# A change to a kernel

A Trainium2 kernel in raw Bass. Each change is traced through the code before it is run; then its result is given, and at the end why.

## The inputs

From the reference program:

~~~python
D_MODEL = 1024
BATCH = 1
SEQ = 256
DEPTH = 2
GRID_W = 64
CTX_LEN = 256
ATTN_HEADS = 4
ATTN_HEAD_DIM = 64
ATTN_V_DIM = 2 * ATTN_HEAD_DIM
ATTN_WIDTH = ATTN_HEADS * ATTN_V_DIM
QK_WIDTH = ATTN_HEADS * 2 * ATTN_HEAD_DIM
POOL_WINDOWS = (2, 4, 8, 16)
POOL_WIDTH = D_MODEL // 4
POOL_GROUP = POOL_WIDTH // len(POOL_WINDOWS)
CONV_WIDTH = D_MODEL // 4
CONV_KERNEL = 31
CONV_PAD = CONV_KERNEL // 2
MIX_WIDTH = ATTN_WIDTH + POOL_WIDTH + CONV_WIDTH
IN_WIDTH = 2 * QK_WIDTH + ATTN_WIDTH + POOL_WIDTH + 2 * CONV_WIDTH
SPLITS = (QK_WIDTH, 2 * QK_WIDTH, 2 * QK_WIDTH + ATTN_WIDTH,
          2 * QK_WIDTH + ATTN_WIDTH + POOL_WIDTH,
          2 * QK_WIDTH + ATTN_WIDTH + POOL_WIDTH + CONV_WIDTH)
FFN_HIDDEN = ((8 * D_MODEL + 3 * 256 - 1) // (3 * 256)) * 256
ROPE_THETA = 10000.0
EPS = 1e-6
BLOCK_Q = 128
HEAD_DIM = 64
MLA_HEADS = D_MODEL // 2 // HEAD_DIM
MLA_NOPE = 64
MLA_ROPE = 32
MLA_QK = MLA_NOPE + MLA_ROPE
MLA_V = HEAD_DIM
Q_BLOCK = 128
def setup_inputs(seed=0):
    out = dict(first_inputs(seed))
    for name, value in second_inputs(seed + 1).items():
        if name != "x":
            out[name + "_2"] = value
    return out
def setup_inputs(seed=0):
    import zlib
    import numpy as np
    out = dict(_drawn_inputs(seed))
    spreads = {}
    factors = {'norm1_g': 6.968,
     'q_norm_g': 8.0,
     'k_norm_g': 8.0,
     'lambda_q1': 4.4,
     'lambda_k1': 7.047,
     'subln_g': 7.154,
     'pool_scale': 8.0,
     'conv_dw_b': 8.0,
     'conv_ln_g': 8.0,
     'conv_ln_b': 8.0,
     'norm2_g': 5.604,
     'attn_norm_2': 6.51,
     'g_cq_2': 8.0,
     'g_ckv_2': 8.0,
     'g_mla_q_2': 8.0,
     'g_mla_k_2': 8.0,
     'g_dil_q_2': 8.0,
     'g_dil_k_2': 8.0,
     'ffn_norm_2': 2.938,
     'conv_b_2': 6.028,
     'lambda_q2': 8.0}
    for name, (base, spread) in spreads.items():
        noise = np.random.default_rng([zlib.crc32(name.encode()), seed]).standard_normal(out[name].shape)
        drawn = base * np.exp(spread * noise) if base else spread * noise
        out[name] = __import__('jax').numpy.asarray(drawn.astype(out[name].dtype))
    for name, factor in factors.items():
        out[name] = (out[name] * factor).astype(out[name].dtype)
    return out
~~~

## The kernel

This version passes the check below. Parts that the changes do not touch are left out, as marked.

~~~python
import math
from contextlib import ExitStack
import numpy as np
import concourse.bass as bass
from concourse import mybir
F32 = mybir.dt.float32
F32R = mybir.dt.float32r
I32 = mybir.dt.int32
ACT = mybir.ActivationFunctionType
ALU = mybir.AluOpType
AXX = mybir.AxisListType.X
P = 128
T = 256
# ... lines 14 to 55 left out
def shape_constants():
# ... lines 57 to 73 left out
    sq = np.concatenate([c[k] for k in ("ident", "ones", "bones", "swap1", "swap2")], axis=1)
# ... lines 75 to 77 left out
    ang = np.concatenate([row[:, None] * inv, col[:, None] * inv], axis=1).astype(np.float32)
# ... lines 79 to 86 left out
    b1 = np.concatenate([cs, sn, rc.reshape(P, 2 * T)], axis=1)
    rel = np.arange(512) - 255
    n = np.abs(rel)
    large = 8 + (np.log(np.maximum(n, 1).astype(np.float32) / np.float32(8))
                 / np.float32(math.log(1024 / 8)) * np.float32(8)).astype(np.int32)
    large = np.minimum(large, 15)
    bucket = (rel > 0) * 16 + np.where(n < 8, n, large)
# ... lines 94 to 100 stand in the diff
    def __init__(self, sem, val):
        self.sem, self.val = sem, val
class Buf:
    def __init__(self, t):
        self.t, self.free = t, []
class Bufs:
    def __init__(self, tensors):
# ... lines 108 to 111 left out
    def give(self, b, *freed_by):
        b.free = list(freed_by)
        self.avail.append(b)
def flat(events):
    out = []
    for e in events:
        if isinstance(e, (list, tuple)):
            out += flat(e)
        elif e is not None:
            out.append(e)
    return out
# ... lines 123 to 126 left out
class Memory:
    def __init__(self, nc, banks):
# ... lines 129 to 137 left out
        def area(off):
# ... lines 139 to 144 left out
            put.end = lambda: c[0]
# ... lines 146 to 156 left out
        for i in range(2 * NSPLIT):
            align(0)
            w, name = ((self.wh, "wh"), (self.wl, "wl"))[i % 2]
            w.append(sb(f"{name}{i // 2}", [P, SLOT], F32R))
# ... lines 161 to 186 left out
        e_off = ra.end()
        self.E1 = [(ra(f"e0_{i}", [P, 512]), ra(f"e1_{i}", [P, 512])) for i in range(2)]
        self.aT1 = ra("aT1", [P, 4, T])
        assert ra.end() <= b1_off
# ... lines 191 to 196 left out
        rb = area(b1_off)
        self.rope1 = rb("rope1", [P, 4, T])
        self.cosx, self.sinx, self.rcnt = self.rope1[:, 0, :], self.rope1[:, 1, :], self.rope1[:, 2:4, :]
        self.poolw = rb("poolw", [P, 4, P])
        self.upad = {s: rb(f"upad{s}", [P, 2, 286]) for s in "xc"}
        self.ppad = {s: rb(f"ppad{s}", [P, 2, 272]) for s in "xc"}
        self.pa, self.pb = rb("pa", [P, 2, 272]), rb("pb", [P, 2, 272])
        rb2 = area(b1_off)
        self.bias = rb2("bias", [P, 8, 512])
# ... lines 206 to 216 left out
        assert r2.end() <= b1_off
        rx = area(ctx_off)
        self.E2 = [rx(f"e2_{i}", [P, 512]) for i in range(2)]
        self.E2.append(area(mod_off)("e2_2", [P, 512]))
        self.pT2.insert(0, rx("pT2_0", [P, 2, T]))
        self.ropeC, self.ropeS = rx("ropeC", [96, T]), rx("ropeS", [96, T])
        assert max(rb.end(), rb2.end()) <= nc.sbuf_usable_end
# ... lines 224 to 231 left out
class Plan:
    def __init__(self, M, pieces):
        self.M, self.pieces = M, pieces
        self.order, self.record, self.count = [], [], {}
        self.banks, self.tmps, self.stats = Bufs(M.banks), Bufs(M.tmp), Bufs(M.st)
# ... lines 237 to 242 left out
        self.info, self.before = {}, {}
    def ev(self, sem, by=1):
        self.count[sem] = self.count.get(sem, 0) + by
        return Ev(sem, self.count[sem])
    def step(self, name, **data):
        self.order.append((name, {k: as_now(v) for k, v in data.items()}))
    def dma(self, upto):
        while self.n_dma < min(upto, len(self.pieces)):
# ... lines 251 to 256 left out
            self.step("piece", r=r, row=row, ne=ne, free=self.raw_free[r], t=t)
# ... lines 258 to 365 left out
def plan_program(M, pieces):
    p = Plan(M, pieces)
    ev, step, banks, tmps, stats, take = p.ev, p.step, p.banks, p.tmps, p.stats, p.take
# ... lines 369 to 371 left out
        for _ in range(min(n, len(bg))):
            bg.pop(0)()
    class Norm:
# ... lines 375 to 377 left out
        def add(self, pair, ready, single=False):
# ... lines 379 to 467 left out
    for n, dst, src, t in ((2, M.xT["c"][:, :, :], "ctxT", t_x["c"]), (8, M.xT["x"][:, :, :], "xT", t_x["x"]),
                           (10, M.lamv[:, :, :, :], "lams", t_lam),
                           (11, M.rope1[:, :, :].rearrange("p a t -> p (a t)"), "cb1", t_b1),
                           (12, M.poolw[:, :, :], "poolw", t_pw)):
# ... lines 472 to 502 left out
        for _ in range(n):
# ... lines 504 to 514 left out
    def heads_norm(b, tok, gain, nfeat, blk, swap, tables, out, out_free, np_=P):
# ... lines 516 to 611 left out
        elif part[0] in "qk":
# ... lines 613 to 632 left out
        t, t_d = ev("mm"), [ev("cdev"), ev("cdev")]
# ... lines 634 to 652 left out
    def attention1(l, streams):
# ... lines 654 to 658 left out
        def scores(u):
            s, h, qt = units[u]
# ... lines 661 to 678 left out
        def weights(u):
            nk = nk_of[units[u][0]]
            d, t_e = state[u]
            t_w = [ev("awt") for _ in range(4)]
# ... lines 683 to 685 left out
        def turned(u):
            s, _, qt = units[u]
# ... lines 688 to 791 left out
    def ffn_down(name, l, s, hid_toks, gate, gate_tok, ready, with_norm, store=None, unscaled=None):
# ... lines 793 to 817 left out
    def ffn1(l, s, toks, fill=None):
        hid_toks, late = [], []
        for i in range(11):
# ... lines 821 to 837 left out
            def parts(i=i, y=y, m=m):
                t = (ev("hid_hi"), ev("hid_lo"))
                step("hidsplit", i=i, y=y, ready=m, t=t,
                     free=flat([region_free, kv_free, q_free["x"], q_free["c"], pc_free["x"], pc_free["c"]]))
                tmps.give(y, *t)
                hid_toks.extend([t, t])
            late.append(parts)
# ... lines 845 to 848 left out
    def lambdas():
        lsum = stats.get()
        t_p, t_s, t_e, t_l = ev("lam"), ev("lam"), ev("lamexp"), [ev("lam") for _ in range(6)]
        step("lambdas", lsum=lsum, free=lsum.free, t_lam=t_lam, t_p=t_p, t_s=t_s, t_e=t_e, t_l=t_l)
        t_lamr.append(t_l[-1])
        stats.give(lsum, t_l[-1])
# ... lines 855 to 870 left out
        for _ in gen:
# ... lines 872 to 877 left out
    def finish_conv(l, s):
        pump(len(bg))
        two.append(conv_post(l, s))
# ... lines 881 to 888 left out
    for pr in range(4):
        n["c"].add(pr, t_x["c"])
# ... lines 891 to 894 left out
    for pr in range(4):
        n["x"].add(pr, t_x["x"])
# ... lines 897 to 903 left out
    before_x.append(lambdas)
# ... lines 905 to 935 left out
    behind.append(lambda: finish_ffn_in("x"))
# ... lines 937 to 940 left out
    for s in "cx":
        hd = ffn1(0, s, ht[s], ffn_step)
        nn, t = ffn_down("dn1", 0, s, hd, mvec(0, s, 5), t_mod[(0, 2)], [], True)
        behind.append(lambda s=s, nn=nn, t=t: finish_layer(s, nn, t))
# ... lines 945 to 959 left out
        for name in names.split():
            portion[name]()
        next(at, None)
    weave(at)
    weave(out)
    mod_fill(8, (2, 0, 0))
    mod_flush()
# ... lines 967 to 973 stand in the diff
                     t_ps=ev("ld_pos", 16))
# ... lines 975 to 1000 stand in the diff
    def store(ch, ts):
        if ch < 3:
            step("store", blocks=(2 * ch, 2 * ch + 2), ready=ts, t=ev("out", 16))
        else:
            step("store", blocks=(6, 7), ready=ts[0], t=ev("out", 16))
            step("store", blocks=(7, 8), ready=ts[1], t=ev("out_end", 16))
    E2, pT2, qs_free = Bufs(M.E2), [Buf(t) for t in M.pT2], []
    s = "x"
    for l in range(2):
# ... lines 1010 to 1014 left out
        def dil_piece(j):
            if j < 4:
# ... lines 1017 to 1023 left out
                pending.append(fin)
# ... lines 1025 to 1040 left out
        def lora_norm():
# ... lines 1042 to 1045 left out
            step("lora1", l=l, bk=(ba, bb, bc), tk=(ta, tb, tc), sq3=sq3, sq_free=[q.free for q in sq3], xg=xg,
                 xg_free=xg.free, a3=a3, kq=kq, kq_free=[q.free for q in kq], k_sq=k_sq, z=z, k_g=k_g)
            kq_use.extend([t] for t in k_sq)
            def rest():
                nq, nkv, br, rq, rk = banks.get(), banks.get(), banks.get(), None, None
                tq, tkv, t_sw = ev("mm"), ev("mm"), ev("mm")
                bfree = flat([nq.free, nkv.free, br.free])
# ... lines 1053 to 1061 left out
                for c in range(5):
                    u = tmps.get()
                    us.append((u, u.free))
                    t_us.append(ev("lu"))
                    c_toks.append((ev("c_hi"), ev("c_lo")))
# ... lines 1067 to 1085 left out
                krr.append(t_kr[2])
            pending.append(rest)
        q_toks, k_toks, v_toks, qs_toks = [], [], [], []
        uq = []
        def queries(j):
# ... lines 1091 to 1096 left out
            pending.append(lambda: q_toks.append(rest()))
        def latent_norm(u, b, tok):
# ... lines 1099 to 1103 left out
            def rest():
                s_, r, y = banks.get(), banks.get(), tmps.get()
                t_s, t_r, t_ln, t_rs, t_d = ev("mm"), ev("mm"), ev("ln"), ev("rs"), [ev("rope") for _ in range(3)]
                step("qn2", u=u, s=s_, s_free=s_.free, r=r, r_free=r.free, sq=sq, t_sq=t_sq, xg=xg, t_xg=t_xg, y=y,
                     y_free=y.free, t_tab=list(t_rope), out_free=flat([rf, qs_free]), t_s=t_s, t_r=t_r, t_ln=t_ln,
# ... lines 1109 to 1114 left out
                qs_toks.append(t_rs)
                return t_d[2]
            return rest
        def mla_values(f):
            for j in range(2):
# ... lines 1120 to 1123 left out
                v_toks.append(x)
        def k_part(hp, f):
# ... lines 1126 to 1128 left out
            def rest():
                nb, r = banks.get(), tmps.get()
                tn, t_l, t_r, o1, o2 = ev("mm"), ev("ln"), ev("rs"), ev("k2"), ev("k2")
                step("mla_k2", l=l, hp=hp, b=b, sq=sq, x=x, nb=nb, nb_free=nb.free, r=r, r_free=r.free,
                     t_krr=krr[0], tn=tn, t_l=t_l, t_r=t_r, o1=o1, o2=o2, rf=rf)
# ... lines 1134 to 1136 left out
                banks.give(nb, t_l)
                banks.give(b, o1)
                tmps.give(r, o2)
                k_toks.append(o2)
            pending.append(rest)
# ... lines 1142 to 1144 left out
        def heads():
# ... lines 1146 to 1154 left out
            def exps(h):
# ... lines 1156 to 1159 left out
                step("exp2", mla=mla, h=h % 8, b=b, t=t, d=d, d_free=d.free, E=E, e_free=flat([E.free, b1_free]),
                     t_bias=list(t_bias), t_b=t_b, t_qs=qs_toks[h % 8 // 2] if mla else None, t_m=t_m, t_e=t_e)
# ... lines 1162 to 1165 left out
            def weights(h):
                d, E, x = st_[h]
                t_w = [ev("awt") for _ in range(3)]
                step("wt2", d=d, E=E, x=x, t_w=t_w)
                stats.give(d, t_w[2])
                st_[h] = (E, t_w[2])
            def turned(h):
# ... lines 1173 to 1175 left out
                step("turn2", E=E, r=r, b=b, free=b.free, pT=pT, pT_free=flat([pT.free, b1_free]), t=t, x=x)
# ... lines 1177 to 1204 left out
        def dil_out(ch, i):
# ... lines 1206 to 1208 left out
            bk.append([(P * (2 * i + j), P, T * j, b) for j in range(2)])
# ... lines 1210 to 1212 left out
        def lat_keys(hp):
            if hp == 0:
                ukv.append(take(("ukv", l), look=False))
# ... lines 1216 to 1218 left out
        def lat_out(ch, i):
# ... lines 1220 to 1227 left out
            nrm.add(2 * ch + i, ts, single=(ch, i) == (1, 1))
# ... lines 1229 to 1251 left out
        hid_free = flat([rf, t2])
        hid_toks, late = [], []
        for i in range(11):
            res = []
            for g in range(2):
# ... lines 1257 to 1261 left out
                res.append((y, t_c[-1]))
                if late:
                    late.pop()()
            def gated(i=i, res=res):
                (yg, tg), (yu, tu) = res
                sg, m, t = ev("silu"), ev("gate"), (ev("hid_hi"), ev("hid_lo"))
                step("gate2", i=i, yg=yg, tg=tg, yu=yu, tu=tu, sg=sg, m=m, free=hid_free, t=t)
                if i == 10:
                    step("log_set")
                tmps.give(yg, m)
                tmps.give(yu, *t)
                hid_toks.extend([t, t])
            late.append(gated)
        late.pop()()
        hfree["x"] = [tk]
        n, t = ffn_down("dn2", l, "x", hid_toks, None, None, [], l == 0, store if l == 1 else None,
                        (M.V(("an", 1)), H["c"], hfree["c"]) if l == 0 else None)
    step("end", t=[Ev("out", p.count["out"]), Ev("out_end", 16), Ev("tscr", 16)])
    return p
class Engine:
    def __init__(self, eng, sems, done):
        self.eng, self.sems, self.done, self.seen = eng, sems, done, {}
    def wait_ge(self, *events):
        for e in flat(events):
            if self.seen.get(e.sem, 0) < e.val:
                self.eng.wait_ge(self.sems[e.sem], e.val)
                self.seen[e.sem] = e.val
    def inc(self, event, by=1):
        self.done[event.sem] = self.done.get(event.sem, 0) + by
        assert self.done[event.sem] == event.val, event.sem
        return self.sems[event.sem], by
def walk(plan, parts):
    for name, data in plan.order:
        if name in parts:
            parts[name](**data)
def tensor_program(pe, on, M, plan):
# ... lines 1298 to 1334 left out
    def mm(out, lhsT, rhs, start, stop):
        return pe.matmul(out, lhsT, rhs, start=start, stop=stop, skip_group_check=True)
    def init(t_cst, **_):
# ... lines 1338 to 1373 left out
    def poolproj(l, s, b, free, ready, t, t_pw=None, **_):
        on.wait_ge(ready, free, Ev("ld_poolw", 16))
# ... lines 1376 to 1388 left out
    def sc1(s, h, qt, L, sc, free, ready, ts, **_):
        on.wait_ge(ready)
        for c in range(2):
            on.wait_ge(free[c])
            mm(sc[c].t[:, 0:L], M.qT1[s][64 * c:64 * c + 64, h, qt * P:qt * P + P], M.kT1[64 * c:64 * c + 64, h, 0:L],
# ... lines 1394 to 1399 left out
    def val1(h, nk, ready, o, free, t, **_):
        on.wait_ge(ready, free)
        for k in range(nk):
            ins = mm(o.t[:, 0:T], M.v1[:, k, P * h:P * h + P], M.aT1[:, k, :], k == 0, k == nk - 1)
        ins.then_inc(*on.inc(t))
    def sub1(sq, a, n, n_free, t, **_):
        on.wait_ge(a, n_free)
# ... lines 1407 to 1413 stand in the diff
        mm(nq.t[:, 0:T], M.ones, s1.t[:, 0:T], True, False)
        mm(nq.t[:, 0:T], M.ones, s1.t[:, T:2 * T], False, False)
        mm(nq.t[:, 0:T], M.ones, s2.t[:, 0:T], False, True).then_inc(*on.inc(tq))
        mm(nkv.t[:, 0:T], M.ones, s2.t[:, T:2 * T], True, False)
        mm(nkv.t[:, 0:T], M.ones, s3.t[:, 0:T], False, True).then_inc(*on.inc(tkv))
        on.wait_ge(z, k_g)
        mm(br.t[0:96, 0:T], M.swap2[0:96, 0:96], xg.t[0:96, 0:T], True, True).then_inc(*on.inc(t_sw))
# ... lines 1421 to 1449 left out
    def sc2(mla, u, bs, free, ready, ts, **_):
        on.wait_ge(ready, free[0])
        for n in range(4):
            qt, i = (n % 2, n // 2) if mla else (n // 2, n % 2)
            o, sl, p0 = bs[i].t[:, T * qt:T * qt + T], slice(qt * P, qt * P + P), 64 * i
            on.wait_ge(free[i])
            if mla:
                ins = mm(o, M.q2[:, 2 * u + i, sl], M.k2[:, 2 * u + i, :], qt == 0, True)
            else:
                ins = mm(o, M.qd[p0:p0 + 64, u, sl], M.kd[p0:p0 + 64, u, :], qt == 0, True)
            if qt:
                ins.then_inc(*on.inc(ts[i]))
    def turn2(E, r, b, free, t, **_):
        on.wait_ge(r, free)
        for kt in range(2):
            for qt in range(2):
                ins = pe.transpose(b.t[:, T * kt + P * qt:T * kt + P * qt + P],
                                   E.t[:, T * qt + P * kt:T * qt + P * kt + P], M.ident)
# ... lines 1468 to 1476 left out
    walk(plan, {"init": init, "gemm": gemm, "gemm_tok": gemm_tok, "nroot": nroot, "mod": mod, "modend": modend,
                "hn2": hn2, "qn2": qn2, "poolproj": poolproj, "conv1": conv1, "conv2": conv2, "sc1": sc1, "turn1": turn1,
                "val1": val1, "sub1": sub1, "tables": tables, "lora2": lora2, "mla_v": mla_v,
                "mla_k1": mla_k1, "mla_k2": mla_k2, "sc2": sc2, "turn2": turn2, "val2": val2})
def scalar_program(act, on, M, plan, io):
# ... lines 1482 to 1487 left out
    def fn(out, in_, func, scale=1.0, bias=0.0, accum=None):
        if func in (ACT.Ln, ACT.Exp):
            log_set()
        elif func not in (ACT.Copy, ACT.Identity, ACT.Square):
            table[0] = func
        if accum is None:
            return act.activation(out, in_, func, bias=bias, scale=scale)
        return act.activation(out, in_, func, bias=bias, scale=scale, accum_out=accum)
    def rsqrt(r, src, n, scale, t_ln, t_rs):
        np_ = src.shape[0]
        fn(r.t[0:np_, 0:n], src, ACT.Ln, scale=scale, bias=M.vcol("eps", 0, 0, np_)).then_inc(*on.inc(t_ln))
        on.wait_ge(t_ln)
        fn(r.t[0:np_, 0:n], r.t[0:np_, 0:n], ACT.Exp, scale=-0.5).then_inc(*on.inc(t_rs))
    def init(t_vec, t_cst, t_c, t_cs, z, **_):
        act.dma_start(M.craw[:, :, :], io["cvec"]).then_inc(*on.inc(t_c, 16))
        act.dma_start(M.cst[:, :], io["csq"]).then_inc(*on.inc(t_cst, 16))
        act.dma_start(M.vec[:, :], io["vecs"]).then_inc(*on.inc(t_vec, 16))
# ... lines 1505 to 1524 left out
    def nfin(first, us, t_us, toks, shift, out, free, **_):
        for i, t_u in enumerate(t_us):
# ... lines 1527 to 1530 left out
            else:
                fn(out[0][:, c, :], u, ACT.Identity, bias=shift[:, c:c + 1]).then_inc(*on.inc(toks[i][0]))
# ... lines 1533 to 1548 left out
    def qn2(u, s, out_free, t_s, t_ln, t_rs, **_):
        on.wait_ge(t_s, out_free)
        c = M.qs[:, 4 * u:4 * u + 4]
        fn(c, s.t[:, 0:4], ACT.Ln, bias=M.vcol("eps96")).then_inc(*on.inc(t_ln))
# ... lines 1553 to 1574 left out
    def conv3(l, s, t_n, t_x):
        on.wait_ge(t_n)
        for j in range(2):
            y = M.pc[s][:, 2 + j, :]
            fn(y, y, ACT.Silu, scale=M.vcol(("clng", l), j), bias=M.vcol(("clnb", l), j)).then_inc(*on.inc(t_x[j]))
# ... lines 1580 to 1606 left out
    def hidsplit(i, y, ready, free, t, **_):
# ... lines 1608 to 1613 left out
    def tables(t_d, t_sin, **_):
        for i, dst in enumerate((M.ropeS, M.ropeC)):
            on.wait_ge(t_d[9 + 8 * i])
            fn(dst[:, :], dst[:, :], ACT.Sin).then_inc(*on.inc(t_sin[i]))
    def lora1(l, bk, tk, sq3, sq_free, xg, xg_free, a3, kq, kq_free, k_sq, z, k_g, **_):
# ... lines 1619 to 1647 left out
    def exp2(mla, h, b, d, E, e_free, t_m, t_e, **_):
        src = b.t if mla else E.t
        on.wait_ge(t_m, e_free)
        for qt in range(2):
            scale = M.qs[:, 2 * h + qt:2 * h + qt + 1] if mla else 1.0
            fn(E.t[:, T * qt:T * qt + T], src[:, T * qt:T * qt + T], ACT.Exp, scale=scale, bias=d.t[:, 2 + qt:3 + qt],
               accum=d.t[:, 4 + qt:5 + qt]).then_inc(*on.inc(t_e[qt]))
# ... lines 1655 to 1660 left out
    def tconv(l, i, g, b, tk, y, free, t_a, **_):
        on.wait_ge(tk, free)
        c = 22 * g + 2 * i
        for j in range(2):
            fn(y.t[:, j * T:j * T + T], b.t[:, j * T:j * T + T], ACT.Identity, scale=M.vcol(("cw", l), 44 + c + j),
               bias=M.vcol(("cb", l), c + j)).then_inc(*on.inc(t_a[j]))
    def gate2(i, yg, tg, yu, sg, m, free, t, **_):
# ... lines 1668 to 1679 left out
def vector_program(dve, on, M, plan):
    tt = dve.tensor_tensor
# ... lines 1682 to 1687 left out
    def init(t_vec, **_):
        on.wait_ge(t_vec)
    def split(k, r, tok, cols, free, hi, lo):
        on.wait_ge(tok, hi, free)
        tt(M.wl[k][:, cols], M.raw[r][:, cols], M.wh[k][:, cols].bitcast(F32),
           ALU.subtract).then_inc(*on.inc(lo))
    def nfin(s, rs, t_rs, first, us, t_us, toks, gain, shift, out, free, ready, **_):
        on.wait_ge(t_rs, ready)
        for i in range(len(us) + 1):
# ... lines 1697 to 1701 left out
            if i:
                hi, u = out[0][:, c - 1, :].bitcast(F32), us[i - 1][0].t[:, 0:T]
                on.wait_ge(toks[i - 1][0], free)
                if shift is None:
                    tt(out[1][:, c - 1, :], u, hi, ALU.subtract).then_inc(*on.inc(toks[i - 1][1]))
                else:
                    stt(out[1][:, c - 1, :], u, shift[:, c - 1:c], hi, ALU.add,
# ... lines 1709 to 1715 left out
    def scaled(b, tk, rs, t_rs, t):
        on.wait_ge(tk, t_rs)
        o = b.t[:, :].rearrange("p (a t) -> p a t", t=T)
        tt(o, o, rs.t[:, 0:T].unsqueeze(1).to_broadcast([P, 2, T]), ALU.mult).then_inc(*on.inc(t))
    def nadd(fold, q, acc, t, ready, sums):
        A, B = acc.t[:, 0:T], acc.t[:, T:2 * T]
        on.wait_ge(ready, t[0])
        tt(acc.t[:, :], acc.t[:, :], q.t[:, :], ALU.add).then_inc(*on.inc(sums[0]))
        if fold:
            on.wait_ge(sums[0])
            tt(A, A, B, ALU.add).then_inc(*on.inc(sums[1]))
    def modend(l, cb, b, t, t_s, **_):
        v = b.t[:, :].rearrange("p (i j r) -> p j i r", i=4, j=4)
        on.wait_ge(t)
        for s in range(2):
            o = M.modT[:, l, s, 16 * cb:16 * cb + 16].rearrange("p (j i) -> p j i", j=4)
            bm = M.V(("bmod", l))[:, 16 * cb:16 * cb + 16].rearrange("p (j i) -> p j i", j=4)
            tt(o, v[:, :, :, s], bm, ALU.add).then_inc(*on.inc(t_s[s]))
        if cb in (0, 2):
            g, at8 = (("n1g", l), 8) if cb == 0 else (("n2g", l), 32)
            on.wait_ge(t_s[1])
            for s in range(2):
                stt(M.amod[:, l, s, 4 * cb:4 * cb + 8], M.modT[:, l, s, at8:at8 + 8], 1.0, M.V(g), ALU.add,
                    ALU.mult).then_inc(*on.inc(t_s[2 + s]))
    def hn2(r, xg, t_xg, rs, y, y_free, tables, np_, out, out_free, t_r, t_rs, t_d, **_):
        v = lambda x: x[0:np_, :].rearrange("p (a t) -> p a t", a=2)
        if r is None:
            on.wait_ge(t_xg, t_rs, out_free)
            tt(out, v(xg.t), v(rs.t), ALU.mult).then_inc(*on.inc(t_d[0]))
            return
        C, S, t_tab = tables
        wide = lambda x: x[0:np_, :].unsqueeze(1).to_broadcast([np_, 2, T])
        on.wait_ge(t_r, t_tab, y_free)
        tt(v(y.t), v(r.t), wide(S), ALU.mult).then_inc(*on.inc(t_d[0]))
        tt(v(xg.t), v(xg.t), wide(C), ALU.mult).then_inc(*on.inc(t_d[1]))
        on.wait_ge(t_d[1])
        tt(v(y.t), v(y.t), v(xg.t), ALU.add).then_inc(*on.inc(t_d[2]))
        on.wait_ge(t_d[2], t_rs, out_free)
        tt(out, v(y.t), v(rs.t), ALU.mult).then_inc(*on.inc(t_d[3]))
    def qn2(u, r, xg, t_xg, y, y_free, t_tab, out_free, t_r, t_d, **_):
        v = lambda x: x[0:96, :].rearrange("p (a t) -> p a t", a=2)
        wide = lambda x: x[0:96, :].unsqueeze(1).to_broadcast([96, 2, T])
        on.wait_ge(t_r, t_tab, y_free)
        tt(v(y.t), v(r.t), wide(M.ropeS), ALU.mult).then_inc(*on.inc(t_d[0]))
        tt(v(xg.t), v(xg.t), wide(M.ropeC), ALU.mult).then_inc(*on.inc(t_d[1]))
        on.wait_ge(t_d[1], out_free)
        tt(M.q2[:, 2 * u:2 * u + 2, :], v(y.t), v(xg.t), ALU.add).then_inc(*on.inc(t_d[2]))
    def glu(s, b, tk, sg, t_sg, free, t, **_):
        on.wait_ge(tk, t_sg, free)
        tt(M.upad[s][:, :, 15:15 + T], b.t[:, :].rearrange("p (a t) -> p a t", a=2),
           sg.t[:, :].rearrange("p (a t) -> p a t", a=2), ALU.mult).then_inc(*on.inc(t))
    def tap(l, s, k, j, ready, free, t, **_):
        src, y = M.upad[s][:, j, k:k + T], M.pc[s][:, 2 + j, :]
        wk = M.V(("cdw", l))[:, 31 * j + k:31 * j + k + 1]
        on.wait_ge(ready)
        if k == 0:
            on.wait_ge(free)
            ts(y, src, wk, ALU.mult, M.vcol(("cdb", l), j), ALU.add).then_inc(*on.inc(t))
        else:
            stt(y, src, wk, y, ALU.mult, ALU.add).then_inc(*on.inc(t))
    def conv1(s, m, ready, t, t_d, **_):
        on.wait_ge(t, ready)
        for j in range(2):
            y = M.pc[s][:, 2 + j, :]
            stt(y, m.t[:, 0:T], -1.0 / 256, y, ALU.mult, ALU.add).then_inc(*on.inc(t_d[j]))
    def conv2(s, rs, a, t_rs, t_n, **_):
        y = M.pc[s][:, 2:4, :]
        on.wait_ge(t_rs, a)
        tt(y, y, rs.t[:, 0:T].unsqueeze(1).to_broadcast([P, 2, T]), ALU.mult).then_inc(*on.inc(t_n))
# ... lines 1785 to 1791 left out
    def wt1(u, l, L, d, t_e, t_lam, t_w, **_):
        E0, Eb = M.E1[u % 2]
        on.wait_ge(t_e, t_lam)
        dve.reciprocal(d.t[:, 6:8], d.t[:, 4:6]).then_inc(*on.inc(t_w[0]))
        on.wait_ge(t_w[0])
        ts(d.t[:, 7:8], d.t[:, 7:8], M.nlam[:, l:l + 1], ALU.mult).then_inc(*on.inc(t_w[1]))
        on.wait_ge(t_w[1])
        ts(Eb[:, 0:L], Eb[:, 0:L], d.t[:, 7:8], ALU.mult).then_inc(*on.inc(t_w[2]))
        on.wait_ge(t_w[2])
        stt(E0[:, 0:L], E0[:, 0:L], d.t[:, 6:7], Eb[:, 0:L], ALU.mult, ALU.add).then_inc(*on.inc(t_w[3]))
    def sub1(l, h, o, rs, dst, dst_free, split_to, split_free, t_lam, t_rs, t_y, p_, **_):
        on.wait_ge(t_rs, dst_free, t_lam)
        stt(dst, o.t[:, 0:T], M.sub2[:, l:l + 1], rs.t[:, 0:T], ALU.mult, ALU.mult).then_inc(*on.inc(t_y))
        if p_:
            on.wait_ge(t_y, p_[0], split_free)
            tt(split_to[1][:, h, :], dst, split_to[0][:, h, :].bitcast(F32), ALU.subtract).then_inc(*on.inc(p_[1]))
    def pcsplit(s, out, ready, free, t, **_):
        on.wait_ge(ready, t[0], free)
        tt(out[1][:, 4:8, :], M.pc[s][:, :, :], out[0][:, 4:8, :].bitcast(F32), ALU.subtract).then_inc(*on.inc(t[1]))
    def stsplit(s, out, ready, free, t, **_):
        on.wait_ge(ready, t[0], free)
        tt(out[1][:, 0:4, :], M.qT1[s][:, :, :], out[0][:, 0:4, :].bitcast(F32), ALU.subtract).then_inc(*on.inc(t[1]))
    def resid(s, at, tk, pair, gate, ready, ts, **_):
        on.wait_ge(ready)
        for j, (o, b) in enumerate(at):
# ... lines 1817 to 1819 left out
            stt(M.xT[s][:, c, :], b.t[:, o:o + T], g, M.xT[s][:, c, :], ALU.mult,
                ALU.add).then_inc(*on.inc(ts[j]))
    def gate1(sl, a, b, tk, y, free, t, **_):
        on.wait_ge(a, tk, free)
        tt(y.t[:, :], sl.t[:, :], b.t[:, :], ALU.mult).then_inc(*on.inc(t))
    def lambdas(lsum, free, t_lam, t_p, t_s, t_e, t_l, **_):
        on.wait_ge(t_lam, free)
        tt(M.lamp[:, :, :].rearrange("p (l a) d -> p l a d", l=2), M.lamv[:, :, 0:4:2, :], M.lamv[:, :, 1:4:2, :],
           ALU.mult).then_inc(*on.inc(t_p))
        on.wait_ge(t_p)
        dve.tensor_reduce(lsum.t[:, 0:4], M.lamp[:, :, :], AXX, ALU.add).then_inc(*on.inc(t_s))
        on.wait_ge(t_e)
        for l in range(2):
            li = 0.8 - 0.6 * math.exp(-0.3 * l)
            n = M.nlam[:, l:l + 1]
            tt(n, lsum.t[:, 5 + 2 * l:6 + 2 * l], lsum.t[:, 4 + 2 * l:5 + 2 * l],
               ALU.subtract).then_inc(*on.inc(t_l[3 * l]))
            on.wait_ge(t_l[3 * l])
            ts(n, n, -li, ALU.add).then_inc(*on.inc(t_l[3 * l + 1]))
# ... lines 1839 to 1845 stand in the diff
        ang, kk = angb.t[0:96, 0:T], kb.t[0:96, 0:T]
        on.wait_ge(t_ps, a_free)
        dve.tensor_copy(ang, rb.t[0:96, 256:512].bitcast(I32)).then_inc(*on.inc(t_d[0]))
        on.wait_ge(t_d[0])
        ts(ang, ang, M.vcol("ifreq", 0, 0, 96), ALU.mult).then_inc(*on.inc(t_d[1]))
        on.wait_ge(t_d[1], b1_free)
        for i, (dst, quarter) in enumerate(((M.ropeS, 0.0), (M.ropeC, 0.25))):
            d = t_d[2 + 8 * i:10 + 8 * i]
            ts(kk, ang, 1.0 / (2 * math.pi), ALU.mult, quarter, ALU.add).then_inc(*on.inc(d[0]))
            on.wait_ge(d[0])
            ts(kk, kk, MAGIC, ALU.add).then_inc(*on.inc(d[1]))
            on.wait_ge(d[1])
            ts(kk, kk, -MAGIC, ALU.add).then_inc(*on.inc(d[2]))
            on.wait_ge(d[2])
            stt(dst[:, :], kk, -C1, ang, ALU.mult, ALU.add).then_inc(*on.inc(d[3]))
            on.wait_ge(d[3])
            stt(dst[:, :], kk, -C2h, dst[:, :], ALU.mult, ALU.add).then_inc(*on.inc(d[4]))
            on.wait_ge(d[4])
            stt(dst[:, :], kk, -C3, dst[:, :], ALU.mult, ALU.add).then_inc(*on.inc(d[5]))
            on.wait_ge(d[5])
            ts(dst[:, :], dst[:, :], quarter * 2 * math.pi, ALU.add, 3.1415925, ALU.min).then_inc(*on.inc(d[6]))
            on.wait_ge(d[6])
            ts(dst[:, :], dst[:, :], -3.1415925, ALU.max).then_inc(*on.inc(d[7]))
    def lora2(l, bk, a3, k_g, rq, rk, t_rs, us, t_us, c_toks, xg, br, t_sw, t_rope, y1, y1_free, t_kr, rf, **_):
        ba, bb, bc = bk
        on.wait_ge(a3, k_g, rf)
        for c, (b, o) in enumerate(((ba, 0), (ba, T), (bb, 0), (bb, T), (bc, 0))):
# ... lines 1873 to 1879 left out
            tt(lo, u, hi.bitcast(F32), ALU.subtract).then_inc(*on.inc(c_toks[c][1]))
        on.wait_ge(t_sw, t_rope, y1_free)
        tt(y1.t[64:96, 0:T], br.t[64:96, 0:T], M.ropeS[64:96, :], ALU.mult).then_inc(*on.inc(t_kr[0]))
        tt(M.krr[64:96, :], xg.t[64:96, 0:T], M.ropeC[64:96, :], ALU.mult).then_inc(*on.inc(t_kr[1]))
        on.wait_ge(t_kr[1])
        tt(M.krr[64:96, :], M.krr[64:96, :], y1.t[64:96, 0:T], ALU.add).then_inc(*on.inc(t_kr[2]))
    def mla_k2(l, hp, b, r, t_krr, t_r, o1, o2, rf, **_):
# ... lines 1887 to 1890 left out
        tt(M.k2[64:96, 2 * hp:2 * hp + 2, :], v3(r.t[64:96, :]), M.krr[64:96, :].unsqueeze(1).to_broadcast([32, 2, T]),
           ALU.mult).then_inc(*on.inc(o2))
    def exp2(mla, h, b, t, d, d_free, E, e_free, t_bias, t_b, t_qs, t_m, **_):
        src = b.t if mla else E.t
        on.wait_ge(t, d_free)
        if not mla:
            on.wait_ge(t_bias, e_free)
            stt(E.t[:, :], b.t[:, :], 0.125, M.bias[:, h, :], ALU.mult, ALU.add).then_inc(*on.inc(t_b))
            on.wait_ge(t_b)
        dve.tensor_reduce(d.t[:, 0:2], src[:, :].rearrange("p (a k) -> p a k", a=2), AXX,
# ... lines 1901 to 1907 left out
    def wt2(d, E, x, t_w, **_):
        on.wait_ge(x)
        dve.reciprocal(d.t[:, 6:8], d.t[:, 4:6]).then_inc(*on.inc(t_w[0]))
        on.wait_ge(t_w[0])
        for qt in range(2):
            e = E.t[:, T * qt:T * qt + T]
            ts(e, e, d.t[:, 6 + qt:7 + qt], ALU.mult).then_inc(*on.inc(t_w[1 + qt]))
    def val2(mla, u, ob, t, y, mix_free, **_):
        c = u + (0 if mla else 4)
        on.wait_ge(t, y[0], mix_free)
        tt(M.H["c"][1][:, c, :], ob.t[:, 0:T], M.H["c"][0][:, c, :].bitcast(F32),
           ALU.subtract).then_inc(*on.inc(y[1]))
    def tconv(l, i, g, b, y, t_a, t_c, **_):
        c = 22 * g + 2 * i
        on.wait_ge(t_a)
        for j in range(2):
            lo, hi = j * T, j * T + T
            stt(y.t[:, lo + 1:hi], b.t[:, lo:hi - 1], M.vcol(("cw", l), c + j), y.t[:, lo + 1:hi], ALU.mult,
                ALU.add).then_inc(*on.inc(t_c[2 * j]))
            on.wait_ge(t_c[2 * j])
            stt(y.t[:, lo:hi - 1], b.t[:, lo + 1:hi], M.vcol(("cw", l), 88 + c + j), y.t[:, lo:hi - 1], ALU.mult,
                ALU.add).then_inc(*on.inc(t_c[2 * j + 1]))
    def gate2(yg, yu, tu, sg, m, **_):
        on.wait_ge(sg, tu)
        tt(yu.t[:, :], yg.t[:, :], yu.t[:, :], ALU.mult).then_inc(*on.inc(m))
    walk(plan, {"init": init, "split": split, "nadd": nadd, "nraw": nraw, "scaled": scaled, "nfin": nfin, "modend": modend, "hn2": hn2, "qn2": qn2, "glu": glu, "tap": tap,
                "conv1": conv1, "conv2": conv2, "exp1": exp1, "wt1": wt1, "sub1": sub1, "pcsplit": pcsplit,
                "stsplit": stsplit, "resid": resid, "gate1": gate1, "lambdas": lambdas, "tables": tables,
                "lora2": lora2, "mla_k2": mla_k2, "exp2": exp2, "wt2": wt2, "val2": val2, "tconv": tconv,
                "gate2": gate2})
def gpsimd_program(pool, on, M, plan, io):
    tt = pool.tensor_tensor
    def init(z, t_pads, **_):
# ... lines 1941 to 1945 left out
    def pools(s, pad_free, t_p, ab_free, out_free, ts, **_):
        pad, pa, pb = M.ppad[s], M.pa, M.pb
        on.wait_ge(t_p, pad_free, ab_free, out_free, Ev("ld_b1", 16))
        tt(pa[:, :, 0:271], pad[:, :, 0:271], pad[:, :, 1:272], ALU.add).then_inc(*on.inc(ts[0]))
        for g, (buf, off) in enumerate(((pa, 7), (pb, 6), (pa, 4), (pb, 0))):
# ... lines 1951 to 1953 left out
            tt(o, buf[p0:p0 + 64, j, off:off + T], M.rcnt[p0:p0 + 64, j, :], ALU.mult).then_inc(*on.inc(ts[3 * g + 1]))
            on.wait_ge(ts[3 * g + 1])
            tt(o, o, pad[p0:p0 + 64, j, 8:8 + T], ALU.subtract).then_inc(*on.inc(ts[3 * g + 2]))
            if g < 3:
                src, dst, n, sh = ((pa, pb, 269, 2), (pb, pa, 265, 4), (pa, pb, 257, 8))[g]
                on.wait_ge(ts[3 * g + 2])
                tt(dst[:, :, 0:n], src[:, :, 0:n], src[:, :, sh:sh + n], ALU.add).then_inc(*on.inc(ts[3 * g + 3]))
    def hidsplit(i, y, free, t, **_):
        hi, lo = (h[:, 2 * i:2 * i + 2, :].rearrange("p a t -> p (a t)") for h in M.hid)
        on.wait_ge(t[0], free)
        tt(lo, y.t[:, :], hi.bitcast(F32), ALU.subtract).then_inc(*on.inc(t[1]))
    def gate2(i, yu, t, free, **_):
        hi, lo = (h[:, 2 * i:2 * i + 2, :].rearrange("p a t -> p (a t)") for h in M.hid)
        on.wait_ge(t[0], free)
        tt(lo, yu.t[:, :], hi.bitcast(F32), ALU.subtract).then_inc(*on.inc(t[1]))
    def lora1(xg, xg_free, z, **_):
        on.wait_ge(xg_free)
        pool.memset(xg.t[0:64, 0:T], 0.0).then_inc(*on.inc(z))
    def store(blocks, ready, t):
        c, e = blocks
# ... lines 1974 to 1980 stand in the diff
        on.wait_ge(free)
        sp.dma_start(M.raw[r][:, 0:ne], io["wts"][row, :, 0:ne]).then_inc(*on.inc(t, 16))
    def load(dst, src, t):
        sp.dma_start(dst, io[src]).then_inc(*on.inc(t, 16))
# ... lines 1985 to 2001 stand in the diff
            on.wait_ge(ready)
# ... lines 2003 to 2009 stand in the diff
        M = Memory(nc, [ctx.enter_context(nc.psum_tensor(f"bank{i}", [P, 512], F32)) for i in range(8)])
        plan = plan_program(M, plan_program(M, None).record)
        sems = {k: ctx.enter_context(nc.semaphore("s_" + k)) for k in plan.count}
        done = {}
        block = ctx.enter_context(nc.Block())
        @block.sync
        def _(eng):
            sync_program(eng, Engine(eng, sems, done), M, plan, io)
        @block.tensor
        def _(eng):
            tensor_program(eng, Engine(eng, sems, done), M, plan)
        @block.scalar
        def _(eng):
            scalar_program(eng, Engine(eng, sems, done), M, plan, io)
        @block.vector
        def _(eng):
            vector_program(eng, Engine(eng, sems, done), M, plan)
        @block.gpsimd
        def _(eng):
            gpsimd_program(eng, Engine(eng, sems, done), M, plan, io)
        assert done == plan.count
# ... lines 2031 to 2036 left out
        row, n, step = PT[key]
# ... lines 2038 to 2108 left out
def kernel(**inputs):
# ... lines 2110 to 2112 left out
    feat = lambda a: np.ascontiguousarray(a.T.reshape(8, P, -1).transpose(1, 0, 2))
    sq, b1, oh, lc = shape_constants()
# ... lines 2115 to 2119 left out
    lams = np.stack([i[k] for k in ("lambda_q1", "lambda_k1", "lambda_q2", "lambda_k2")], axis=1)
    arrays = {
        "wts": _pieces(i),
        "vecs": _vectors(i),
        "xT": feat(i["x"][0]),
        "ctxT": feat(i["ctx"][0]),
        "cvec": feat(np.stack([i["c"][0], i["c_ctx"]], axis=0)),
        "csq": sq,
        "cb1": b1,
        "onehot": oh,
# ... lines 2130 to 2143 stand in the diff
    y = np.asarray(r.results[0]["out_x"])
    return np.ascontiguousarray(y.transpose(1, 0, 2).reshape(1024, T).T)[None]
~~~

## The check

Each version is built for the chip and then run in the instruction-level simulator with its race detector on. The run must end, and the outputs must be finite and agree with the reference within bounds. A version can fail by a data race, a semaphore race, a deadlock, NaN or inf, wrong values, a read of memory that it has not written, or a refusal by the build. The simulator fills memory that was never written with NaN and refuses most reads of bytes that still belong to an earlier tile.

## Change 1, to the kernel above

~~~diff
--- before.py
+++ after.py
@@ -94,7 +94,7 @@
     oh = (np.arange(32)[:, None] == bucket[None, :]).astype(np.float32)
     cnt = (n <= 64).astype(int) + ((rel % 4 == 0) & (n <= 256)) + ((rel % 16 == 0) & (n <= 1024))
     lc = np.where(cnt > 0, np.log(np.maximum(cnt, 1)), -1e30)
-    lc = np.broadcast_to(lc, (8, 512))
+    lc = np.broadcast_to(lc, (P, 512))
     f = lambda a: np.ascontiguousarray(a, dtype=np.float32)
     return f(sq), f(b1), f(oh), f(lc)
 class Ev:
@@ -967,7 +967,7 @@
     ht["x"] = norm["x"].finish(amod[:, 1, 0, 8:16], mvec(1, "x", 3), H["x"], hfree["x"], [last_x["x"], t_mod[(1, 2)]])
     b1_free = [Ev(k, p.count[k]) for k in ("mm", "rope", "tap", "pool", "ppad", "cact", "nacc", "h_lo", "nu", "resid")]
     t_bias, t_rope, small = [], [], {}
-    tscr_free = []
+    tscr_done = []
     def load_tables():
         a, b, c = tmps.get(), tmps.get(), tmps.get()
         small.update(oh=a, lc=b, rb=c, t_oh=ev("ld_oh", 16), t_lc=ev("ld_lc", 16), t_rb=ev("ld_rb", 16),
@@ -975,26 +975,35 @@
         step("tab_in", free=flat([a.free, b.free, c.free]), **small)
     def tables():
         bb, angb, kb = banks.get(), tmps.get(), tmps.get()
-        t, t_l, t_w = ev("mm"), ev("tab"), ev("tscr", 16)
+        t, t_l = ev("mm"), ev("tab")
         t_d = [ev("tab") for _ in range(18)]
         t_sin = [ev("sin"), ev("sin")]
         step("tables", b=bb, free=bb.free, angb=angb, a_free=flat([angb.free, kb.free]), kb=kb, b1_free=b1_free, t=t,
-             t_l=t_l, t_w=t_w, t_d=t_d, t_sin=t_sin, **small)
+             t_l=t_l, t_d=t_d, t_sin=t_sin, **small)
         tmps.give(small["oh"], t)
         banks.give(bb, t_l)
-        tmps.give(small["lc"], t_w)
+        small["t_l"] = t_l
         tmps.give(small["rb"], t_d[0], t)
         tmps.give(angb, t_d[-1])
         tmps.give(kb, t_d[-1])
-        tscr_free[:] = [t_w]
         t_rope[:] = [t_sin[1]]
-    def load_bias():
-        t_in = [ev("bias_in", 16), ev("bias_in", 16)]
-        step("bias_in", free=flat([tscr_free, b1_free]), t_in=t_in)
-        t_bias[:] = t_in
+    def copy_out(i):
+        t = ev("tscr", 16)
+        step("bias_out", i=i, lc=small["lc"], ready=small["t_l"], t=t)
+        tscr_done.append(t)
+        if i == 3:
+            tmps.give(small["lc"], *tscr_done)
+    def copy_in(i):
+        t = ev("bias_in", 16)
+        step("bias_in", i=i, free=flat([tscr_done, b1_free]), t=t)
+        t_bias.append(t)
     def bias_step(i):
-        if i < 3:
-            (load_tables, tables, load_bias)[i]()
+        if i < 2:
+            (load_tables, tables)[i]()
+        elif i < 6:
+            copy_out(i - 2)
+        elif 9 <= i < 13:
+            copy_in(i - 9)
     hd = ffn1(1, "x", ht["x"], bias_step)
     n, t = ffn_down("dn1", 1, "x", hd, mvec(1, "x", 5), t_mod[(1, 2)], [], True,
                     unscaled=(M.V(("an", 0)), H["c"], hfree["c"]))
@@ -1407,7 +1416,7 @@
         mm(n.t[:, 0:T], M.ones, sq.t[:, 0:T], True, True).then_inc(*on.inc(t))
     def tables(b, free, oh, rb, t_oh, t_rb, t, **_):
         on.wait_ge(t_oh, t_rb, free)
-        mm(b.t[0:8, :], rb.t[0:32, 0:8], oh.t[0:32, :], True, True).then_inc(*on.inc(t))
+        mm(b.t[:, :], rb.t[0:32, 0:P], oh.t[0:32, :], True, True).then_inc(*on.inc(t))
     def lora2(sq3, a3, xg, z, k_g, nq, nkv, br, bfree, tq, tkv, t_sw, **_):
         s1, s2, s3 = sq3
         on.wait_ge(bfree, a3)
@@ -1839,7 +1848,7 @@
             ts(M.sub2[:, l:l + 1], M.V(("subln", l)), 1.0 - li, ALU.mult).then_inc(*on.inc(t_l[3 * l + 2]))
     def tables(b, angb, kb, a_free, b1_free, lc, rb, t_lc, t_ps, t, t_l, t_d, t_sin, **_):
         on.wait_ge(t, t_lc)
-        tt(lc.t[0:8, :], b.t[0:8, :], lc.t[0:8, :], ALU.add).then_inc(*on.inc(t_l))
+        tt(lc.t[:, :], b.t[:, :], lc.t[:, :], ALU.add).then_inc(*on.inc(t_l))
         MAGIC, C1, C2 = 12582912.0, 6.28125, 2.0 * math.pi - 6.28125
         C2h = float(np.float32(np.int32(C2 * 2 ** 20) / 2.0 ** 20))
         C3 = C2 - C2h
@@ -1974,7 +1983,16 @@
         if e < 8:
             on.wait_ge(ready)
             pool.dma_start(io["out"][:, c:e, :], M.xT["x"][:, c:e, :]).then_inc(*on.inc(t, 16))
-    walk(plan, {"init": init, "pool": pools, "hidsplit": hidsplit, "gate2": gate2, "lora1": lora1,
+    def bias_out(i, lc, ready, t):
+        on.wait_ge(ready)
+        src = lc.t[:, :].unsqueeze(1).to_broadcast([P, 2, 512])
+        pool.dma_start(io["tscr"][:, 2 * i:2 * i + 2, :], src).then_inc(*on.inc(t, 16))
+    def bias_in(i, free, t):
+        on.wait_ge(free)
+        h, qt = i // 2 * 4, i % 2
+        src = bass.AP(io["tscr"].tensor, h * 512 * P + 255 - P * qt, [[511, P], [512 * P, 4], [1, T]])
+        pool.dma_start(M.bias[:, h:h + 4, qt * T:qt * T + T], src).then_inc(*on.inc(t, 16))
+    walk(plan, {"init": init, "pool": pools, "bias_out": bias_out, "bias_in": bias_in, "hidsplit": hidsplit, "gate2": gate2, "lora1": lora1,
                 "store": store})
 def sync_program(sp, on, M, plan, io):
     def piece(r, row, ne, free, t):
@@ -1985,17 +2003,9 @@
     def tab_in(free, oh, lc, rb, t_oh, t_lc, t_rb, t_ps):
         on.wait_ge(free)
         sp.dma_start(oh.t[0:32, :], io["onehot"]).then_inc(*on.inc(t_oh, 16))
-        sp.dma_start(lc.t[0:8, :], io["lcnt"]).then_inc(*on.inc(t_lc, 16))
-        sp.dma_start(rb.t[0:32, 0:8], io["relb"]).then_inc(*on.inc(t_rb, 16))
+        sp.dma_start(lc.t[:, :], io["lcnt"]).then_inc(*on.inc(t_lc, 16))
+        sp.dma_start(rb.t[0:32, 0:P], io["relb"]).then_inc(*on.inc(t_rb, 16))
         sp.dma_start(rb.t[0:96, 256:512].bitcast(I32), io["pos"].to_broadcast([96, T])).then_inc(*on.inc(t_ps, 16))
-    def tables(lc, t_l, t_w, **_):
-        on.wait_ge(t_l)
-        sp.dma_start(io["tscr"], lc.t[0:8, :].unsqueeze(1).to_broadcast([8, P, 512])).then_inc(*on.inc(t_w, 16))
-    def bias_in(free, t_in):
-        on.wait_ge(free)
-        for qt in range(2):
-            src = bass.AP(io["tscr"].tensor, 255 - P * qt, [[511, P], [512 * P, 8], [1, T]])
-            sp.dma_start(M.bias[:, :, qt * T:qt * T + T], src).then_inc(*on.inc(t_in[qt], 16))
     def store(blocks, ready, t):
         c, e = blocks
         if e == 8:
@@ -2003,7 +2013,7 @@
             sp.dma_start(io["out"][:, c:e, :], M.xT["x"][:, c:e, :]).then_inc(*on.inc(t, 16))
     def end(t):
         on.wait_ge(t)
-    walk(plan, {"piece": piece, "load": load, "tab_in": tab_in, "tables": tables, "bias_in": bias_in, "store": store,
+    walk(plan, {"piece": piece, "load": load, "tab_in": tab_in, "store": store,
                 "end": end})
 def build(nc, io):
     with ExitStack() as ctx:
@@ -2130,14 +2140,14 @@
         "lcnt": lc,
         "poolw": pw,
         "lams": np.ascontiguousarray(np.broadcast_to(lams[None], (P, 2, 4, 64))),
-        "relb": np.ascontiguousarray(i["rel_bias_2"]),
+        "relb": np.ascontiguousarray(np.repeat(i["rel_bias_2"], P // 8, axis=1)),
         "pos": np.ascontiguousarray(i["positions_2"]),
     }
     nc = bacc.Bacc("TRN2", target_bir_lowering=False, num_devices=1)
     io = {}
     for k, a in arrays.items():
         io[k] = nc.dram_tensor("in_" + k, a.shape, mybir.dt.from_np(a.dtype), kind="ExternalInput").ap()
-    io["tscr"] = nc.dram_tensor("tscr", (8, P, 512), F32, kind="Internal").ap()
+    io["tscr"] = nc.dram_tensor("tscr", (P, 8, 512), F32, kind="Internal").ap()
     io["out"] = nc.dram_tensor("out_x", (P, 8, T), F32, kind="ExternalOutput").ap()
     build(nc, io)
     r = run_bass_kernel_spmd(nc, [{"in_" + k: a for k, a in arrays.items()}], core_ids=[0])
~~~

### Trace

1. Hunks in order.
 - `lc` is broadcast to 128 rows instead of 8.
 - The plan: `tscr_free` becomes `tscr_done`; event `t_w` is dropped; `load_bias` becomes `copy_out(0..3)` and `copy_in(0..3)`, on semaphores `tscr` and `bias_in`; `bias_step` uses indices 0, 1, 2 to 5 and 9 to 12; tmp `lc` is returned later.
 - TensorE `tables`: output is all of bank `b`, stationary operand `rb.t[0:32, 0:P]`.
 - VectorE `tables`: the add covers 128 partitions.
 - GpSimd gains `bias_out` and `bias_in`.
 - Sync: `tab_in` loads wider `lc` and `rb`; `tables` and `bias_in` are removed.
 - Host: `relb` is repeated 16 times per column; `tscr` becomes (P, 8, 512).

2. Shapes. `np.repeat(i["rel_bias_2"], P // 8, axis=1)` makes column r hold head r // 16, so an 8-column table gives 128 columns. The load fills `rb.t[0:32, 0:P]`; positions fill columns 256 to 511, so the two do not meet. The matmul has K = 32, M = 128, N = 512 and writes 2 KiB per partition, exactly one bank, with start True. The Trainium skill's page on PSUM allows that output size. VectorE adds one PSUM input and one SBUF input, which is legal, over 128 rows all written: `b` by the matmul (`t`) and `lc` by its load (`t_lc`), both waited on by `on.wait_ge(t, t_lc)`. The matmul waits `t_oh, t_rb, free`. Closed.

3. Does the scratch layout still hold 128 copies per head? `src = lc.t[:, :].unsqueeze(1).to_broadcast([P, 2, 512])` goes to `tscr[:, 2i:2i+2, :]`. The flat row is 8r + j. Trip i = 0 writes j = 0, 1; i = 1 writes j = 2, 3; i = 3 writes j = 6, 7. For head h, r runs from 16h to 16h + 15, so its flat rows run from 128h to 128h + 127. Head 0 ends at row 127 (r = 15, j = 7), and head 7 covers rows 896 to 1023. That equals the old (8, P, 512) order, so the flat bytes are the same.

4. The read-back. `h, qt = i // 2 * 4, i % 2` gives (0,0), (0,1), (4,0), (4,1): all eight heads and both halves, each once. The source element is h·65536 + 255 − 128qt + 511p + 65536a + k, which is row p of the head's table at column 255 − 128qt − p + k. For p = 0, qt = 0 the columns are 255 to 510. For p = 127, qt = 1 they are 0 to 255. All lie within 512. The destination `M.bias[:, h:h + 4, qt * T:qt * T + T]` is [128, 4, 256], matching the source. Steps in the destination after dim 0 stay inside the partition row. Closed.

5. Is a copy-in ordered behind every copy-out? Events on `tscr` are 16, 32, 48, 64. At `copy_in`, `flat([tscr_done, b1_free])` holds all four, so GpSimd waits for 64. Four DMAs may be in flight on one semaphore, and the Trainium skill's page on DMA warns that an intermediate value does not identify which transfer landed. The wait for 16 alone would be unsafe, but nothing is issued until 64, the total of all increments ever made, so all four must have landed. The DRAM read is ordered.

6. The same question for `bias_in`. Values are 16 to 64. `exp2` takes `t_bias=list(t_bias)` and waits on every entry before the `stt` reading `M.bias`. If all four copies were planned, the last wait is 64, again the total. The DMAs write disjoint parts of `M.bias`.

7. Overwriting the area. `M.bias` aliases `rope1`, `poolw`, the pads and `pa`. `copy_in` still carries `b1_free`, with the same event list as before, and the copy-ins come later in the plan than the old load did. GpSimd waits on it before each issue. Closed for the listed events.

8. Lifetime of `lc`. It was returned in `tables`; it is now returned when `i == 3` by `tmps.give(small["lc"], *tscr_done)`. The next owner receives all four events and so waits for 64. The DMA reads of `lc` wait on `small["t_l"]`, the add's completion. `small["t_l"] = t_l` is set after the `tables` step call, so no duplicate keyword arises. Pool pressure: at `tables` this code holds five tmps (three plus `angb`, `kb`); afterwards only `lc` of these stays, so the new code does not raise that peak.

9. Could GpSimd hang? `bias_out` waits on VectorE's `t_l`, planned earlier; `bias_in` waits on its own earlier DMAs and on events counted before `load_tables`. Every engine walks the same plan order and each new wait points backwards, so no cycle follows. `on.inc` requires one increment order per semaphore: `tscr` and `bias_in` are now incremented by GpSimd only, and each DMA adds 16.

10. The remaining wait `Ev("tscr", 16)` in `end` is now below the total of 64. Does it leave a copy unordered or meet several increments? The list waits on `out` and `out_end` first. Those stores descend from the attention, whose `exp2` waited on `bias_in`, whose DMAs were issued after `tscr` reached 64. The semaphore is already 64 there, so the weak value is harmless.

11. Operand legality on GpSimd's queue: the DMAs run SBUF to DRAM and DRAM to SBUF, with no PSUM. The old sync-queue copies used the same tensors, and that queue cannot cast, so the dtypes are equal. A source may repeat under the same page's rules, and each destination element is named once. Each copy has a few hundred runs of 1 or 2 KiB, not an element-sized pattern.

12. Is `bias_step` called with indices up to 12? The `fill` call is inside the left-out lines of `ffn1`. The printed `for i in range(11)` would give at most 10 if the call passes i itself, and then copy-ins 2 and 3 would be missing, leaving heads 4 to 7 without bias. If the call stands inside a two-way loop over the gate and up products, the index reaches 21 and all four are planned. The old `if i < 3` fits both. The deciding line is not printed, and no printed line establishes the failure.

13. Weighing. Layout, addressing, operands, lifetimes and waits all close. The riskiest new access is the GpSimd read of `tscr`; it closes by `free=flat([tscr_done, b1_free])` reaching 64. The unseen call count of `fill` is the main residual risk, and it would appear as unwritten or stale bias bytes. The forecast is a pass.

Verdict before the run: it passes the check (chance of passing: 80 in 100).

### Result

The version failed with a semaphore race.

~~~text
SemaphoreRace: Pool (I-22424) waits for semaphore $159 s_tscr >= 16, which can be met by Pool (I-22399) (incremented it to 16) and also by Pool (I-22408) (incremented it to 64): on hardware the wait may pass after either.
~~~

## Trying a fix

The message says that Pool's wait for `s_tscr >= 16` can be met by I-22399, the increment to 16, or by I-22408, the increment to 64. `copy_out` appends four events, 16 to 64, to `tscr_done`. `Engine.wait_ge` waits for each in turn, so Pool, likely in `bias_in`, first waits for 16 while four DMAs are in flight. The later increments are ordered neither after that wait nor after the first DMA's. The line `tscr_done.append(t)` sets this off; step 5 looked only at the final 64. A repair must wait for the total alone. Keeping only the newest event cures both `bias_in` and the next owner of `lc`. The same slip stands in `t_bias.append(t)`, and `Ev("tscr", 16)` at the end is below the total too.

~~~diff
--- before.py
+++ after.py
@@ -991,5 +991,5 @@
         t = ev("tscr", 16)
         step("bias_out", i=i, lc=small["lc"], ready=small["t_l"], t=t)
-        tscr_done.append(t)
+        tscr_done[:] = [t]
         if i == 3:
             tmps.give(small["lc"], *tscr_done)
@@ -997,5 +997,5 @@
         t = ev("bias_in", 16)
         step("bias_in", i=i, free=flat([tscr_done, b1_free]), t=t)
-        t_bias.append(t)
+        t_bias[:] = [t]
     def bias_step(i):
         if i < 2:
@@ -1286,5 +1286,5 @@
         n, t = ffn_down("dn2", l, "x", hid_toks, None, None, [], l == 0, store if l == 1 else None,
                         (M.V(("an", 1)), H["c"], hfree["c"]) if l == 0 else None)
-    step("end", t=[Ev("out", p.count["out"]), Ev("out_end", 16), Ev("tscr", 16)])
+    step("end", t=[Ev("out", p.count["out"]), Ev("out_end", 16), Ev("tscr", p.count["tscr"])])
     return p
 class Engine:
~~~

After the fourth `copy_out` the list holds only 64, the total, so every wait on `tscr` counts all four increments. `exp2` likewise waits only for the last planned `bias_in` event, 64 if all four copies are planned, and the end waits for the `tscr` total. No DMA, buffer or order moves, so no new cycle arises. The remaining risk is the left-out call of `fill`, which must reach index 12, or a further fault that the first hid. Chance of passing: 85 in 100.

The patched version read memory that it had not written, or went out of bounds.

~~~text
RuntimeError: Attempt to read data for sbuf tensor bias_112 (id: 69) accessed memory that's potentially conflicting with
  - upadx_106 (line 144, 
~~~

### A second try, on top of the first

The run shows that the first fault is gone and another one that it hid now shows. The message, cut after `upadx_106`, says that a read of `bias_112` meets bytes of `upadx`. Per partition, in fp32 elements, `rope1` takes 1024 and `poolw` 512, so without padding `upadx` covers 1536 to 2107. Head 4 of `M.bias` starts at 2048. Copy-ins 0 and 1 write heads 0 to 3; copy-ins 2 and 3, at indices 11 and 12, write heads 4 to 7. A gap from head 4 on fits `fill` stopping at 10, as `for i in range(11)` gives; the call is left out, so this is likely. The line `elif 9 <= i < 13:` is the fault. All four copy-ins must fit by index 10; 6 to 9 directly follow the copy-outs.

~~~diff
--- before.py
+++ after.py
@@ -1003,6 +1003,6 @@
         elif i < 6:
             copy_out(i - 2)
-        elif 9 <= i < 13:
-            copy_in(i - 9)
+        elif 6 <= i < 10:
+            copy_in(i - 6)
     hd = ffn1(1, "x", ht["x"], bias_step)
     n, t = ffn_down("dn1", 1, "x", hd, mvec(1, "x", 5), t_mod[(1, 2)], [], True,
~~~

Indices 6 to 9 plan all four copy-ins, so every head and both halves of `M.bias` are written, and `exp2` waits for 64 on `bias_in`. The last copy-out is at index 5, so each copy-in still waits for 64 on `tscr`. The earlier place is safe because `b1_free` is fixed beforehand and the old load stood at index 2. GpSimd waits earlier, but only on earlier work. A further hidden fault remains possible. Chance of passing: 88 in 100.

The patched version passed the check.

The run confirms all four copy-ins are planned with indices 6 to 9; it was not run on a chip. This hunk cures the unwritten heads, giving up the three-index gap after the copy-outs. `fill` stopping at 10 guesses at a left-out line, and its last index stays unconfirmed. The first try quieted the check on `tscr`. "A repair must wait for the total alone" is false: one semaphore per DMA would do.

## Why change 1 failed

A wait may count some of the DMA increments in flight on one semaphore only if every other one in flight is ordered after the wait or after those counted. The check's message applies this rule, and the Trainium skill's DMA page agrees, asking for one semaphore per in-flight slot. Before the change, `tscr` had one DMA. `bias_in` already had two sync-queue DMAs, waited at 16 and 32, which passed; no printed line orders one increment after the other, and why the check accepted that pair is not shown.

This race would not harm a chip: no `bias_in` DMA issues until the count reaches the sum of all `tscr` increments, so every copy-out has landed.

The second fault is one of data. A wait for every planned event covers only the copies that were planned, so `exp2` could wait on all of `t_bias` and still read heads that nothing had written. On a chip those heads would hold what was left in that area.

The trace in hindsight. Step 5 went wrong: "The wait for 16 alone would be unsafe, but nothing is issued until 64" is sound for the data, but it lets the final wait excuse the earlier ones, which `for e in flat(events)` emits first. Step 6 repeats this for `bias_in`, where no run tested it alone, and step 8's "waits for 64" hides the same four waits. Step 10 finds the weak value in `end` harmless. That holds for the data; no run tested that line alone.

Step 12 raised the right doubt and then set it aside. The second run bears it out: copy-ins for heads 4 to 7 were missing, and the patched version, which plans all four by index 9, passes. Step 13 named what the fault would look like, "unwritten or stale bias bytes", and still forecast a pass. Its "waits all close" is false, because it rests on step 5 and again looks only at the final 64.

To carry over. When one DMA is split into several in flight on one semaphore, write out every wait the helper emits, and check that each value, not only the total, can be met by only one set of increments. Give each in-flight DMA its own semaphore, or wait only for the sum of all that are in flight, or issue each DMA only after a wait that counts the one before it. Count the calls that plan the pieces as well: a wait on all planned events says nothing of a piece that was never planned.
